# A change to a kernel

A Trainium2 kernel in Tile. Each change is traced through the code before it is run; then its result is given, and at the end why.

## The inputs

From the reference program:

~~~python
D_MODEL = 1024
BATCH = 1
SEQ = 256
DEPTH = 1
N_META = 16
ATTN_HEADS = 4
ATTN_HEAD_DIM = 64
ATTN_VALUE_DIM = 2 * ATTN_HEAD_DIM
ATTN_WIDTH = ATTN_HEADS * ATTN_VALUE_DIM
CONV_WIDTH = D_MODEL - ATTN_WIDTH
CONV_K = 3
MIX_WIDTH = ATTN_WIDTH + CONV_WIDTH
IN_PROJ_WIDTH = 3 * ATTN_WIDTH + 3 * CONV_WIDTH
N_EXPERTS = 16
EC_CAPACITY_FACTOR = 2
D_FF_EXPERT = 2 * D_MODEL
ROPE_THETA = 10000.0
Q_BLOCK = 128
NORM_EPS = 1e-6
N_BRANCHES = 4
BRANCH_WIDTH = 512
D_FF = 4 * D_MODEL
DN_HEADS = 4
DN_HEAD_DIM = 128
DN_CONV = 4
DN_CHUNK = 64
MLA_HEADS = 4
MLA_Q_RANK = 256
MLA_KV_RANK = 128
MLA_NOPE = 128
MLA_ROPE = 64
MLA_V = 128
MLA_QK_DIM = MLA_NOPE + MLA_ROPE
SG_GROUPS = 4
SG_GROUP_DIM = 128
SG_CHUNK = 128
FOX_HEADS = 4
FOX_HEAD_DIM = 128
D_IN = sum(IN_SPLITS)
_drawn_inputs = setup_inputs
def setup_inputs(seed=0):
    out = dict(first_inputs(seed))
    for name, value in second_inputs(seed + 1).items():
        if name != "x":
            out[name + "_2"] = value
    return out
def setup_inputs(seed=0):
    import zlib
    import numpy as np
    out = dict(_drawn_inputs(seed))
    spreads = {}
    factors = {'lambda_q1': 8.0,
     'attn_subln_g': 3.729,
     'ffn_norm_g': 3.964,
     'mla_q_norm_g_2': 6.351,
     'mla_kv_norm_g_2': 3.432,
     'mla_qk_q_g_2': 6.075,
     'mla_qk_k_g_2': 6.016,
     'fox_q_norm_g_2': 4.181,
     'fox_k_norm_g_2': 4.613,
     'dn_out_norm_g_2': 3.466,
     'sg_v_norm_g_2': 4.938,
     'sg_b_s_2': 3.411}
    for name, (base, spread) in spreads.items():
        noise = np.random.default_rng([zlib.crc32(name.encode()), seed]).standard_normal(out[name].shape)
        drawn = base * np.exp(spread * noise) if base else spread * noise
        out[name] = __import__('jax').numpy.asarray(drawn.astype(out[name].dtype))
    for name, factor in factors.items():
        out[name] = (out[name] * factor).astype(out[name].dtype)
    return out
~~~

## The kernel

This version passes the check below. Parts that the changes do not touch are left out, as marked.

~~~python
from contextlib import ExitStack, nullcontext
import numpy as np
import concourse.bass as bass
import concourse.tile as tile
from concourse import mybir
F32 = mybir.dt.float32
F32R = mybir.dt.float32r
BF = mybir.dt.bfloat16
I32 = mybir.dt.int32
AF = mybir.ActivationFunctionType
ALU = mybir.AluOpType
AX = mybir.AxisListType
PSUM = bass.MemoryType.PSUM
EPS = 1e-6
NE = 16
CAP = 34
L1 = 272
TT = ((128, 16), (128, 144), (16, 0))
MR = 48
CONST = {}
def _consts():
    f = np.float32
    out, at = [], 0
    def put(name, a):
        nonlocal at
        a = np.asarray(a, f)
        full = np.zeros((128, a.shape[1]), f)
        full[: a.shape[0]] = a
        CONST[name] = (at, a.shape[1], a.shape[0])
        out.append(full)
        at += a.shape[1]
    i = np.arange(128)
    put("ident", np.eye(128))
    rot = np.zeros((128, 128))
    for b in range(0, 128, 64):
        for j in range(32):
            rot[b + 32 + j, b + j] = -1.0
            rot[b + j, b + 32 + j] = 1.0
    put("rot", rot)
# ... lines 40 to 44 left out
    put("tri", (i[:, None] <= i[None, :]))
    put("ones", np.ones((128, 128)))
    put("iota", np.broadcast_to(np.arange(1, CAP + 1, dtype=f), (128, CAP)))
    return np.concatenate(out, axis=1)
CONSTS1 = _consts()
class Ctx:
    holds = []
def persistent(g, ctx):
    tc, nc = g.tc, g.nc
    g.slots, g.nchunk = [], -1
    g.ws, g.nsplit = [], -1
    g.cst = ctx.enter_context(tc.tile_pool(name="cst", bufs=1))
    g.ident = g.cst.tile([128, 128], F32, name="ident")
# ... lines 58 to 64 left out
def load_ident(g):
    at, n, _ = CONST["ident"]
    g.nc.scalar.dma_start(g.ident, g.I["consts"][:, at : at + n])
def load_const(g, pool, name, tag=None, eng=None):
    at, n, rows = CONST[name]
    t = pool.tile([rows, n], F32, tag=tag or "c_" + name, name="c_" + name)
    (eng or g.nc.sync).dma_start(t, g.I["consts"][:rows, at : at + n])
    return t
class Split:
    def __init__(self, tiles, per, cols):
        self.tiles, self.per, self.cols = tiles, per, cols
    def __getitem__(self, ix):
        p, k = ix[0], ix[1]
        if self.cols:
            lo = ix[2].start
            i = lo // self.per
            return self.tiles[i][p, k, lo - i * self.per : ix[2].stop - i * self.per]
        return self.tiles[k // self.per][(p, k % self.per) + tuple(ix[2:])]
def load(g, src, a, b, loads=1):
    nc = g.nc
    g.nchunk += 1
    pool = g.slots[g.nchunk % len(g.slots)]
    r = pool.tile([128, 2048], F32, tag="raw", name="raw")
    rv = r[:, : a * b].rearrange("p (a b) -> p a b", a=a)
    for i in range(loads):
# ... lines 90 to 98 stand in the diff
    else:
# ... lines 100 to 123 stand in the diff
    r = pool.tile([128, n], F32, tag=tag, name="rs_r")
    ins = nc.vector.tensor_scalar(t[:rows], ss[:rows], 1.0 / width, EPS, op0=ALU.mult, op1=ALU.add)
    nc.gpsimd.tensor_tensor(r[:rows], t[:rows], g.nhalf[:rows, :n], op=ALU.pow)
    return (r, ins) if first else r
def keep_warm(g, n, ins, p):
    z = g.ident.bitcast(BF)
    with g.tc.issue_after(ins.ins):
        for _ in range(n):
            g.nc.tensor.matmul(p[:, :256], z[:, 0:128], z, start=True, stop=True)
def block1(g):
    tc, nc, I = g.tc, g.nc, g.I
    lam_init = 0.8 - 0.6
    tw = dict(reuse_waits="tile")
    p1 = g.cl.enter_context(tc.tile_pool(name="p1", bufs=1))
    cM = ExitStack()
    w = cM.enter_context(tc.tile_pool(name="w_1", bufs=2, side="right"))
    g.ws, g.nsplit = [w], -1
    px = cM.enter_context(tc.tile_pool(name="px", bufs=1, side="right"))
    x2 = p1.tile([MR, 1024], F32, name="x2")
    xin = [g.h[:, 0], g.h[:, 1], x2]
    vec = p1.tile([128, 21], F32, name="vec")
    cw, fg = vec[:, 0:12].rearrange("p (j k) -> p j k", j=3), vec[:, 12:20]
    convh = px.tile([128, 4, L1], F32R, name="convh")
    convl = px.tile([128, 4, L1], F32R, name="convl")
    hT = px.tile([128, 8, L1], F32, name="hT")
    qT = px.tile([128, 4, L1], F32, tag="qT", name="qT")
    kT = px.tile([128, 4, L1], F32, tag="kT", name="kT")
    with ExitStack() as cA:
        sm = cA.enter_context(tc.tile_pool(name="sm1", bufs=4))
        pA = cA.enter_context(tc.tile_pool(name="pA", bufs=1))
        wA = cA.enter_context(tc.tile_pool(name="wA", bufs=2))
        w3 = cA.enter_context(tc.tile_pool(name="w3", bufs=2))
        ps = cA.enter_context(tc.tile_pool(name="psA", bufs=2, space=PSUM))
        pt = cA.enter_context(tc.tile_pool(name="psT", bufs=2, space=PSUM))
        pz = cA.enter_context(tc.tile_pool(name="psZ", bufs=1, space=PSUM))
        pa = cA.enter_context(tc.tile_pool(name="psO", bufs=2, space=PSUM))
# ... lines 160 to 173 stand in the diff
        xh = pA.tile([128, 8, L1], F32R, name="xh")
        xl = pA.tile([128, 8, L1], F32R, name="xl")
        mg = p1.tile([128, 8], F32, name="mg")
        vr = pA.tile([21, 128], F32, name="vr")
        vv = pA.tile([128, 3, 4, 128], F32, name="vv")
        ucv = pA.tile([128, 4, L1 + 2], F32, name="ucv")
        osb = [pA.tile([128, 4, 128], F32, name=f"osb{i}") for i in range(2)]
        osm = pA.tile([128, 128], F32, name="osm")
        R = pA.tile([128, L1], F32, name="R")
        R2 = pA.tile([128, L1], F32, name="R2")
        ones = pA.tile([128, 128], F32, name="ones1")
        zero = wA.tile([128, 128], F32, tag="aT", name="zero")
        nc.vector.memset(zero, 0.0)
        nc.gpsimd.memset(ones, 1.0)
# ... lines 188 to 233 stand in the diff
                    nc.vector.tensor_scalar(
                        dg[i][:rows, :rows], g.ident[:rows, :rows], r[:rows, i : i + 1], None, op0=ALU.mult
                    )
            with tc.issue_after(mm.ins):
                for i, (rows, col) in enumerate(TT):
                    nc.tensor.matmul(p[:, col : col + rows], ones[:rows], dg[i][:rows, :rows], start=True, stop=True)
            nc.vector.tensor_copy(R, p[:, :L1])
            for t in (cos, sin):
                nc.gpsimd.tensor_tensor(t, t, R, op=ALU.mult)
            nc.gpsimd.tensor_tensor(R2, R, R, op=ALU.mult)
            return r
        def rope(dst, p, scale):
            s = w3.tile([128, L1], F32, tag="rs_s", name="rope_s")
            nc.scalar.activation(s, p[:, :L1], AF.Copy, scale=scale)
            rp = pt.tile([128, 512], F32, tag="pt", name="rope_r")
            nc.tensor.matmul(rp[:, :L1], rot, s, start=True, stop=True)
# ... lines 250 to 253 left out
        def softmax_T(s, rows):
# ... lines 255 to 258 left out
            for j in range(2):
                nc.scalar.activation(
                    e[:rows, j], s[:rows, j, :L1], AF.Exp, bias=nm[:rows, j : j + 1], accum_out=sums[:rows, j : j + 1]
# ... lines 262 to 270 left out
            p = pa.tile([128, 512], F32, tag="pt", name="aT_p")
            for kt, (kr, kc) in enumerate(TT):
                nc.tensor.transpose(p[:kr, kt * 128 : kt * 128 + rows], a1[:rows, kc : kc + kr], g.ident[:rows, :rows])
# ... lines 274 to 278 left out
        def attend(h):
            for i, (rows, col) in enumerate(TT[:2]):
                s = pz.tile([128, 2, 512], F32, tag="pz", name="scores")
                for j in range(2):
                    nc.tensor.matmul(
                        s[:rows, j, :L1],
                        qT[64 * j : 64 * j + 64, h, col : col + rows],
                        kT[64 * j : 64 * j + 64, h, :],
# ... lines 287 to 290 left out
                o = pa.tile([128, 512], F32, tag="pt", name="o_p")
                for kt, (kr, kc) in enumerate(TT):
# ... lines 293 to 295 left out
                nc.scalar.activation(osb[i][:, h], o[:rows, :128], AF.Copy)
        def attend_meta():
            s = pz.tile([128, 2, 512], F32, tag="pz", name="scores")
            nc.vector.memset(s[:, :, :L1], 0.0)
            for h in range(4):
                for j in range(2):
                    nc.tensor.matmul(
                        s[32 * h : 32 * h + 16, j, :L1],
                        qT[64 * j : 64 * j + 64, h, 0:16],
                        kT[64 * j : 64 * j + 64, h, :],
# ... lines 306 to 309 left out
            o = pa.tile([128, 512], F32, tag="pt", name="o_p")
            nc.vector.memset(o[:, :128], 0.0)
            for kt, (kr, kc) in enumerate(TT):
# ... lines 313 to 317 left out
            nc.scalar.activation(osm, o[:, :128], AF.Copy)
        def subln(src, n, col, rows):
            sq = wA.tile([128, 4, 128], F32, tag="e", name="osq")[:, :n]
            nc.gpsimd.tensor_tensor(sq, src, src, op=ALU.mult)
            ss = sm.tile([128, 4], F32, tag="oss", name="oss")
            nc.vector.tensor_reduce(ss[:, :n], sq, axis=AX.X, op=ALU.add)
            r = rstd(g, sm, ss[:, :n], 128, n, 128, tag=f"ors{n}")
            nc.vector.tensor_tensor(
                sq, src, r.rearrange("p (h o) -> p h o", o=1).to_broadcast([128, n, 128]), op=ALU.mult
            )
            p = pt.tile([128, 512], F32, tag="pt", name="mixT_p")
            for h in range(n):
                nc.tensor.transpose(p[:, h * 128 : h * 128 + 128], sq[:, h], g.ident)
            pv = p[:, : n * 128].rearrange("p (h t) -> p h t", h=4)[:, :, :rows]
            mh = atth[:, :, col : col + rows]
            nc.scalar.activation(mh, pv, AF.Copy, scale=sub8)
            nc.vector.scalar_tensor_tensor(
                attl[:, :, col : col + rows], pv, sub8, mh.bitcast(F32), op0=ALU.mult, op1=ALU.subtract
            )
        def vblock(b, p):
            s = w3.tile([128, L1], F32, tag="rs_s", name="v_s")
            nc.scalar.activation(s, p[:, :L1], AF.Copy)
            q = pt.tile([128, 512], F32, tag="pt", name="v_p")
            for i, (rows, col) in enumerate(TT):
                nc.tensor.transpose(q[:rows, i * 128 : i * 128 + 128], s[:, col : col + rows], g.ident)
            nc.vector.tensor_tensor(
                vv[:, 0:2, b],
                q[:, 0:256].rearrange("p (a b) -> p a b", a=2),
                r[:, 0:2].rearrange("p (h o) -> p h o", o=1).to_broadcast([128, 2, 128]),
                op=ALU.mult,
# ... lines 348 to 360 stand in the diff
            nc.vector.tensor_copy(vec, p[:, 0:21])
            nc.vector.tensor_scalar(sub8, vec[:, 20:21], 1.0 - lam_init, None, op0=ALU.mult)
            lp = wA.tile([128, 2, 64], F32, tag="e", name="lp")
            nc.vector.tensor_tensor(lp, lamv[:, 0::2], lamv[:, 1::2], op=ALU.mult)
            ls = pA.tile([128, 2], F32, name="ls")
            nc.vector.tensor_reduce(ls, lp, axis=AX.X, op=ALU.add)
            le = pA.tile([128, 2], F32, name="le")
            nc.scalar.activation(le, ls, AF.Exp)
            nc.vector.tensor_tensor(nlam, le[:, 1:2], le[:, 0:1], op=ALU.subtract)
            nc.vector.tensor_scalar(nlam, nlam, -lam_init, None, op0=ALU.add)
        lamv = pA.tile([128, 4, 64], F32, name="lamv")
        kinds = {"q": 0, "k": 512, "v": 1024, "x": 1536, "b": 2048, "c": 2560}
# ... lines 373 to 402 stand in the diff
                    rope(kT[:, b], p, 1.0)
                elif kd == "v":
                    vblock(b, p)
# ... lines 406 to 411 stand in the diff
                    u = ucv[:, b, 1 : L1 + 1]
                    nc.vector.tensor_tensor(u, p[:, :L1], u, op=ALU.mult)
                    nc.gpsimd.tensor_tensor(u, u, R2, op=ALU.mult)
                else:
                    t = w3.tile([128, L1], F32, tag="rs_s", name="cv")
                    nc.scalar.activation(t, ucv[:, b, 0:L1], AF.Copy, scale=cw[:, 0, b : b + 1])
                    for tap in (1, 2):
                        nc.vector.scalar_tensor_tensor(
                            t, ucv[:, b, tap : tap + L1], cw[:, tap, b : b + 1], t, op0=ALU.mult, op1=ALU.add
                        )
                    nc.gpsimd.tensor_tensor(t, t, R, op=ALU.mult)
# ... lines 423 to 433 stand in the diff
    g.Sg = rx.tile([128, 2, 8, 64], F32, name="Sg")
    nc.gpsimd.memset(g.xg, 0.0)
    nc.gpsimd.memset(g.Sg, 0.0)
    g.S = rx.tile([128, 2, 8, CAP], F32R, name="S")
    g.Sm = rx.tile([MR, 8, CAP], F32R, name="Sm")
    g.pos = rx.tile([128, 3, NE], F32, tag="pos", name="pos")
    g.aff = aff = rx.tile([128, 3, NE], F32, tag="aff", name="aff")
    with ExitStack() as c1:
        pB = c1.enter_context(tc.tile_pool(name="pB", bufs=1, **tw))
        po = c1.enter_context(tc.tile_pool(name="psO", bufs=2, space=PSUM, **tw))
        pt = c1.enter_context(tc.tile_pool(name="psR", bufs=4, space=PSUM, **tw))
# ... lines 445 to 447 left out
        nc.vector.tensor_tensor(gw, gw, fg.rearrange("p (k o) -> p k o", o=1).to_broadcast([128, 8, NE]), op=ALU.mult)
        tri = pB.tile([128, 128], BF, name="tri")
        trim = pB.tile([16, MR], BF, name="trim")
        one = pB.tile([128, 128], BF, name="one")
        nc.vector.tensor_copy(tri, trif)
        nc.vector.memset(trim, 0.0)
        nc.vector.tensor_copy(trim[:, 0:16], trif[:16, :16])
        nc.vector.tensor_copy(trim[:, 32:48], trif[:16, :16])
        nc.vector.memset(one, 1.0)
        four = pB.tile([128, NE], F32, name="four")
        nc.vector.tensor_tensor(four, g.ident[:, 0:NE], g.ident[:, 32 : 32 + NE], op=ALU.add)
        for a in (64, 96):
            nc.vector.tensor_tensor(four, four, g.ident[:, a : a + NE], op=ALU.add)
# ... lines 461 to 466 left out
        sqj = pB.tile([128, 256], BF, name="sqj")
        def logits(ds):
            ins = None
            for d in ds[::-1]:
                c = 32 * (d % 4)
                with tc.issue_after(ins.ins) if ins else nullcontext():
                    i = nc.tensor.matmul(lgT[c : c + NE, :L1], gw[:, d], hT[:, d], start=(d < 4), stop=(d > 3))
                ins = ins or i
        for c in range(4):
            cs = slice(c * 256, c * 256 + 256)
            wh, wl = chunk(g, I["w_out"][0][:, cs].rearrange("(k p) f -> p k f", p=128), 8, 256, cols=True)
            for j in range(2):
                d = 2 * c + j
                js = slice(j * 128, j * 128 + 128)
                o = po.tile([128, 512], F32, tag="po", name="wo_p")
                for n, k in enumerate((4, 5, 6, 7, 0, 1, 2, 3)):
                    mh, ml = (atth, attl) if k < 4 else (convh, convl)
                    nc.tensor.matmul(o[:, :L1], wh[:, k, js], mh[:, k % 4], start=(n == 0), stop=False)
                    nc.tensor.matmul(o[:, :L1], wh[:, k, js], ml[:, k % 4], start=False, stop=False)
                    nc.tensor.matmul(o[:, :L1], wl[:, k, js], mh[:, k % 4], start=False, stop=(n == 7))
                nc.vector.tensor_tensor(hT[:, d], o[:, :L1], hT[:, d], op=ALU.add)
            if c:
                logits(((0, 1, 2, 3), (4, 5), (6, 7))[c - 1])
            p = pt.tile([128, 512], F32, tag="pt", name="h_p")
            pm = pt.tile([128, 512], F32, tag="pt", name="hm_p")
            for j in range(2):
                d = 2 * c + j
                hm3 = pB.tile([128, MR], F32, tag="hm3", bufs=2, name="hm3")
                nc.gpsimd.tensor_copy(hm3.rearrange("p (o t) -> p o t", o=3), mb(hT[:, d, 0:16], 3))
                for i, (rows, col) in enumerate(TT[:2]):
                    u = p[:, i * 256 + j * 128 : i * 256 + j * 128 + 128]
                    nc.tensor.transpose(u, hT[:, d, col : col + rows], g.ident)
                nc.tensor.transpose(pm[:MR, j * 128 : j * 128 + 128], hm3, g.ident)
# ... lines 500 to 502 left out
            for i in range(3):
                rows, src = (MR, pm[:MR, :256]) if i == 2 else (128, p[:, i * 256 : i * 256 + 256])
                last = nc.scalar.activation(sqj[:rows], src, AF.Square, accum_out=ss[:rows, i, c : c + 1])
            if c < 3:
                nc.vector.tensor_copy(g.h[:, :, cs], p.rearrange("p (t f) -> p t f", t=2))
                nc.vector.tensor_copy(x2[:, cs], pm[:MR, :256])
        for i, (rows, col) in enumerate(TT):
            ins = nc.tensor.matmul(tok[:rows, i], lgs[:, col : col + rows], four, start=True, stop=True)
        warm(g.W[0], ins)
        cM.close()
        if g.dbg and "h1" in g.dbg:
            nc.sync.dma_start(g.dbg["h1"][0:16], x2[0:16])
# ... lines 515 to 526 left out
        r, ins = rstd(g, pB, ss3, 128, 3, 1024, tag="r3", first=True)
        nc.vector.tensor_reduce(nb, tok, axis=AX.X, op=ALU.max)
        nc.vector.tensor_tensor(z, tok, b3(nb), op=ALU.subtract)
        ins = nc.vector.tensor_tensor(z, z, b3(r), op=ALU.mult)
        with tc.issue_after(ins.ins):
            nc.vector.tensor_copy(g.h[:, :, cs], p.rearrange("p (t f) -> p t f", t=2))
        ins = nc.scalar.activation(aff, z, AF.Exp)
        with tc.issue_after(ins.ins):
            nc.scalar.activation(x2[:, cs], pm[:MR, :256], AF.Copy)
# ... lines 536 to 539 left out
        affT_p = pt.tile([128, 512], F32, tag="pt", name="affT_p")
        for i, (rows, col) in enumerate(TT):
            ins = nc.tensor.transpose(affT_p[:NE, col : col + rows], aff[:rows, i], g.ident[:rows, :rows])
        warm(g.W[1], ins)
        affT = pB.tile([NE, L1], F32, name="affT")
        sel = pB.tile([NE, L1], F32, name="sel")
        selm = pB.tile([NE, MR], F32, name="selm")
        m8 = pB.tile([NE, 8], F32, name="m8")
        for n in range(5):
            src = affT if n else affT_p[:NE, :L1]
            nc.vector.max(m8, src)
# ... lines 551 to 560 stand in the diff
            if i == 2:
                src, rows = selm, MR
            nc.tensor.transpose(p[:rows, i * NE : i * NE + NE], src, g.ident[:NE, :NE])
        st3 = pB.tile([128, 3, NE], BF, name="selT")
        nc.vector.tensor_copy(st3[:MR, 2], p[:MR, 2 * NE : 3 * NE])
        nc.vector.tensor_copy(st3[:, 0:2], p[:, : 2 * NE].rearrange("p (t e) -> p t e", t=2))
        pp = pt.tile([128, 512], F32, tag="pt", name="pos_p")
        nc.tensor.matmul(pp[:MR, 2 * NE : 3 * NE], trim, st3[:16, 2], start=True, stop=True)
        for i in range(2):
# ... lines 570 to 573 left out
            ins = nc.tensor.matmul(o, tri, st3[:, i], start=False, stop=True)
        warm(g.W[2], ins)
        ins = nc.vector.tensor_tensor(
            g.pos[:, 0:2], pp[:, : 2 * NE].rearrange("p (t e) -> p t e", t=2), st3[:, 0:2], op=ALU.mult
        )
        with tc.issue_after(ins.ins):
            nc.vector.tensor_tensor(g.pos[:MR, 2], pp[:MR, 2 * NE : 3 * NE], st3[:MR, 2], op=ALU.mult)
        g.hh, g.hl = [], []
        ph = c1.enter_context(tc.tile_pool(name="hs", bufs=2, side="right", **tw))
        for i in range(2):
            a = rt.tile([128, 1024], F32R, tag=f"hh{i}", name=f"hh{i}")
            b = rt.tile([128, 1024], F32R, tag=f"hl{i}", name=f"hl{i}")
            hs = ph.tile([128, 1024], F32, tag="hs", name="hs")
            with tc.issue_after(late):
                nc.scalar.activation(a, g.h[:, i], AF.Copy, scale=r[:, i : i + 1])
            with tc.issue_after(late):
                nc.scalar.activation(hs, g.h[:, i], AF.Copy, scale=r[:, i : i + 1])
            nc.gpsimd.tensor_tensor(b, hs, a.bitcast(F32), op=ALU.subtract)
            g.hh.append(a)
            g.hl.append(b)
        g.hm = rt.tile([MR, 1024], F32R, tag="hm", name="hm")
        ml = slice(32, 48)
        with tc.issue_after(late):
            nc.scalar.activation(g.hm, x2, AF.Copy, scale=r[:MR, 2:3])
        with tc.issue_after(late):
            nc.scalar.activation(x2[ml], x2[ml], AF.Copy, scale=r[ml, 2:3])
        nc.gpsimd.tensor_tensor(g.hm[ml], x2[ml], g.hm[ml].bitcast(F32), op=ALU.subtract)
def places(g, hf):
    nc = g.nc
    es = slice(hf * 8, hf * 8 + 8)
    io = g.iota.rearrange("p (o c) -> p o c", o=1)
    ps = g.pos[:, :, es].rearrange("p t (e o) -> p t e o", o=1)
    for i in range(3):
        rows = MR if i == 2 else 128
        nc.vector.tensor_tensor(
            g.Sm if i == 2 else g.S[:, i],
            io[:rows].to_broadcast([rows, 8, CAP]),
            ps[:rows, i].to_broadcast([rows, 8, CAP]),
            op=ALU.is_equal,
        )
def weigh(g, hf):
    es = slice(hf * 8, hf * 8 + 8)
    for i in range(2):
        ins = g.nc.gpsimd.tensor_tensor(
            g.Sg[:, i, :, 0:CAP],
            g.S[:, i].bitcast(F32),
            g.aff[:, i, es].rearrange("p (e o) -> p e o", o=1).to_broadcast([128, 8, CAP]),
# ... lines 621 to 623 left out
def gather(g, ps):
    nc = g.nc
    parts = [(h[i], g.S[:, i]) for i in range(2) for h in (g.hh, g.hl)] + [(g.hm, g.Sm)]
    for k in range(8):
        p = ps.tile([128, 512], F32, tag="mt", name="gat_p")
        o = p[:, : 8 * CAP]
        for n, (h, S) in enumerate(parts):
# ... lines 631 to 634 left out
        xg = g.xg[:, k, :, 0:CAP]
        if k % 2:
            nc.scalar.activation(xg, pv, AF.Copy, scale=g.fg[:, k : k + 1])
        else:
            nc.vector.tensor_scalar(xg, pv, g.fg[:, k : k + 1], None, op0=ALU.mult)
def moe(g, pc):
    tc, nc, I = g.tc, g.nc, g.I
    HALF = (slice(0, 64), slice(64, 128))
    with ExitStack() as c:
        wk = c.enter_context(tc.tile_pool(name="wkm", bufs=2))
        ps = c.enter_context(tc.tile_pool(name="psm", bufs=2, space=PSUM))
        def pair(p, x, w, first, last):
            for n in range(2):
                nc.tensor.matmul(p[HALF[n]], x, w[:, n * 512 : n * 512 + 512], start=first, stop=last)
        for e in range(g.NEXP):
            if e == 0:
                places(g, 0)
                gather(g, ps)
                last = weigh(g, 0)
            if e == min(8, g.NEXP - 1):
                with tc.issue_after(last.ins):
                    q2 = params2(g, pc)
            if e == min(10, g.NEXP - 1):
                with tc.issue_after(g.last.ins), tc.issue_after(g.lastv.ins):
                    params2_calc(g, q2, *(ps.tile([128, 512], F32, tag="mt", name="ws_p") for _ in range(2)))
            sT_p = ps.tile([128, 512], F32, tag="mt", name="sT_p")
            for i in range(2):
                for n in range(2):
                    nc.tensor.matmul(
                        sT_p[HALF[n], i * 128 : i * 128 + 128], g.Sg[:, i, e % 8], g.ident, start=True, stop=True
# ... lines 665 to 667 left out
            hT = wk.tile([128, 16, 64], F32, tag="hT", bufs=1, name="hT")
            for fh in range(2):
                for nm, weights in (("g", I["w_gate"]), ("u", I["w_up"])):
                    p = ps.tile([128, 512], F32, tag="p" + nm, bufs=1, name="p" + nm)
                    for kq in range(4):
                        w = load(
# ... lines 674 to 688 left out
                    pt = ps.tile([128, 512], F32, tag="mt", name="gT_p")
                    for j in range(4):
                        js = slice(j * 128, j * 128 + 128)
                        nc.tensor.transpose(pt[:, js], s[:, js], g.ident)
                    if nm == "g":
                        sl = wk.tile([128, 512], F32, tag="sl", name="sl")
                        nc.scalar.activation(sl, pt, AF.Silu)
                    else:
                        h = hT[:, fh * 8 : fh * 8 + 8].rearrange("p (n j) c -> p j n c", n=2)
                        pv, sv = (x.rearrange("p (j n c) -> p j n c", j=4, n=2) for x in (pt, sl))
                        nc.vector.tensor_tensor(h, sv, pv, op=ALU.mult)
            if e == 7:
                places(g, 1)
                gather(g, ps)
                last = weigh(g, 1)
            py = ps.tile([128, 512], F32, tag="py", bufs=2, name="py")
            for q in range(8):
                w = load(g, I["w_down"][0, e, q * 256 : (q + 1) * 256].rearrange("(k p) f -> p k f", p=128), 2, 1024)
                for kk in range(2):
                    K = q * 2 + kk
                    pair(py, hT[:, K], w[:, kk], K == 0, K == 15)
            ys = wk.tile([128, 512], F32, tag="s", name="ys")
            g.last = nc.scalar.activation(ys, py, AF.Copy)
            for i in range(2):
                pn = [ps.tile([128, 512], F32, tag="mt", name="cmb_p") for _ in range(2)]
# ... lines 714 to 722 left out
def _consts2():
    f = np.float32
    out, at = [], 0
    def put(name, a):
        nonlocal at
        a = np.asarray(a, f)
        CONST[name] = (at + CONSTS1.shape[1], a.shape[1], 128)
        out.append(np.broadcast_to(a, (128, a.shape[1])))
        at += a.shape[1]
# ... lines 732 to 747 left out
def params2(g, pool):
    nc, I = g.nc, g.I
    q = Ctx()
    dma = nc.sync.dma_start
    def row(name, src, n):
        t = pool.tile([128, n], F32, name="r_" + name)
        dma(t, src.broadcast_to([128, n]))
        return t
    q.inv = load_const(g, pool, "inv")
    q.tri0 = load_const(g, g.rt, "tri", tag="hh1")
    q.rows = g.rt.tile([98, 128], F32, tag="hl0", name="p_rows")
# ... lines 759 to 761 left out
    def vec(src):
        n = src.shape[0]
        dma(q.rows[q.n : q.n + n], src)
# ... lines 765 to 791 left out
    q.half = pool.tile([128, 2, 128], F32, name="half")
# ... lines 793 to 797 left out
def params2_calc(g, q, pw, pw2):
# ... lines 799 to 801 left out
    nc.tensor.transpose(pw[:, 0:98], q.rows, g.ident[:98, :98])
# ... lines 803 to 805 left out
    for gi in range(4):
        nc.tensor.transpose(pw2[:, gi * 128 : gi * 128 + 128], q.sgw[:, gi], g.ident)
    nc.vector.tensor_tensor(q.wsT, v4(pw2), mb(q.tri0), op=ALU.mult)
    nc.gpsimd.memset(q.half, 0.0)
    for c in range(2):
        nc.gpsimd.memset(q.half[64 * c : 64 * c + 64, c], 1.0)
# ... lines 812 to 820 left out
    c3 = float(np.float32(rest - c2))
    for c in (c1, c2, c3):
# ... lines 823 to 829 left out
def hb(ap, n=4):
    rows = ap.shape[0]
    return ap.rearrange("p (h o) -> p h o", o=1).to_broadcast([rows, n, 128])
def mb(ap, n=4):
    rows, c = ap.shape
    return ap.rearrange("p (o c) -> p o c", o=1).to_broadcast([rows, n, c])
def v4(ap, n=4):
    return ap.rearrange("p (h c) -> p h c", h=n)
BANK = dict(pj="pj", ml="pj", tr="pt", dl="pd", sg="pt", at="pa", ao="pa")
BANK["as"] = "pa"
BANKS = dict(pj=3, pt=2, pd=1, pa=2)
# ... lines 841 to 844 left out
def block2(g, q):
    tc, nc, I = g.tc, g.nc, g.I
    TS = [slice(0, 128), slice(128, 256)]
# ... lines 848 to 851 left out
    with ExitStack() as c0:
        sm = c0.enter_context(tc.tile_pool(name="sm2", bufs=3, **tw))
        raw_pool(g, c0, "raw_2", g.RAW2, side="right", **tw)
        g.ws, g.nsplit = [c0.enter_context(tc.tile_pool(name="w_2", bufs=4, side="right", **tw))], -1
# ... lines 856 to 858 left out
        px = c1.enter_context(tc.tile_pool(name="px2", bufs=1, **tw))
        cP = ExitStack()
        pq = {tag: cP.enter_context(tc.tile_pool(name=tag + "2", bufs=n, space=PSUM)) for tag, n in BANKS.items()}
        def bank(role, name):
            tag = BANK[role]
            return pq[tag].tile([128, 512], F32, tag=tag, name=name)
        xh = px.tile([128, 8, 256], F32R, name="x2h")
        xl = px.tile([128, 8, 256], F32R, name="x2l")
        def to_T(hn, gain, xh, xl, ptp):
            done = []
            for k in range(8):
                p = ptp("nT_p")
                for t in range(2):
                    nc.tensor.transpose(p[:, TS[t]], hn[t][:, k * 128 : (k + 1) * 128], g.ident)
                a = nc.scalar.activation(xh[:, k], p[:, :256], AF.Copy, scale=gain[:, k : k + 1])
                b = nc.vector.scalar_tensor_tensor(
                    xl[:, k], p[:, :256], gain[:, k : k + 1], xh[:, k].bitcast(F32), op0=ALU.mult, op1=ALU.subtract
                )
                done.append((a, b))
# ... lines 878 to 882 left out
        for n in range(2):
            ns = slice(n * 512, n * 512 + 512)
            for t in range(2):
                z = tn.tile([128, 512], BF, tag="z", name="f_z")
                e = nc.vector if n and t else nc.gpsimd
                hold1 = e.tensor_tensor(ys[t][:, ns], g.h[:, t, ns], fg[:, ns], op=ALU.mult)
# ... lines 889 to 895 left out
        hold2 = nc.vector.scalar_tensor_tensor(ms[:, 1], ms[:, 0], EPS, ms[:, 1], op0=ALU.mult, op1=ALU.add)
# ... lines 897 to 907 left out
        hv = {"1": hold1, "2": hold2, "3": hold4, "0": None}
        ha = {"1": getattr(g, "last", None), "2": hold3, "0": None}
        g.holds = [(ha[x], hv[y], nc.vector) for x, y in zip(*str(g.NH).split("9"))]
        to_T(hn, q.n1, xh, xl, lambda nm: bank("tr", nm))
        cN.close()
        W = I["w_in_2"][0]
# ... lines 914 to 931 left out
        def proj_A(col, n, done, ticks=g.TK):
            for c in range(0, n, 256):
                wh, wl = chunk(g, W[:, col + c : col + c + 256].rearrange("(k p) f -> p k f", p=128), 8, 256, cols=True)
                for j in range(2):
                    p = bank("pj", "pA_p")
                    o = p[:, :256]
                    js = slice(j * 128, j * 128 + 128)
# ... lines 939 to 944 left out
        def proj_B(col, n):
            ps = [bank("pj", "pB_p") for _ in range(2)]
            for kh in range(2):
                wh, wl = chunk(
# ... lines 949 to 960 left out
        pm = c1.enter_context(tc.tile_pool(name="mg2", bufs=1))
        mg = pm.tile([128, 8, 256], F32, name="merged")
        at, end = CONST["tri"][0], CONST["inv"][0]
        cs = pm.tile([128, end - at], F32, name="consts")
# ... lines 965 to 970 left out
        pD = c1.enter_context(tc.tile_pool(name="pD", bufs=1))
# ... lines 972 to 978 left out
        def slot(tag, shape, dt=F32):
# ... lines 980 to 987 left out
        def row_rstd(x, n, width, norm):
            sq = junk(width)
# ... lines 990 to 1011 left out
        qT = pD.tile([128, 4, 256], F32, tag="sC", name="dn_qT")
        kT = pD.tile([128, 4, 256], F32, tag="sA", name="dn_kT")
# ... lines 1014 to 1028 left out
        def delta():
# ... lines 1030 to 1042 left out
            for t in range(2):
                nc.tensor.matmul(gp[:, t * 4 : t * 4 + 4], q.bt, gg[:, t], start=True, stop=True)
                nc.tensor.matmul(gp[:, 8 + t * 4 : 12 + t * 4], q.bo, gg[:, t], start=True, stop=True)
                for c in range(2):
                    at = 16 + 8 * t + 4 * c
# ... lines 1048 to 1062 left out
            kd = pD.tile([128, 2, 4, 128], F32, name="kd")
# ... lines 1064 to 1180 left out
            for c in range(4):
# ... lines 1182 to 1208 left out
                for h in range(4):
                    hs = slice(h * 128, h * 128 + 128)
# ... lines 1211 to 1282 left out
        def latent_c():
            ml.cTh = slot("vn", [128, 3, 256], F32R)
            ml.cTl = slot("gu", [128, 3, 256], F32R)
            for t in range(2):
                y = heads("hml", "ml_y").rearrange("p h c -> p (h c)")[:, :384]
                ss = sm.tile([128, 2], F32, tag="ml_ss", name="ml_ss")
                src = abk[t][:, 8:392]
# ... lines 1290 to 1307 left out
        def latent_q():
            ml.qnT = slot("fq", [128, 4, 256])
            ml.qrT = slot("fB0", [128, 2, 256])
            wh, wl = chunk(g, I["mla_w_uq_2"][0].rearrange("(k p) f -> p k f", p=128), 2, 768)
# ... lines 1312 to 1332 left out
        def latent_k():
# ... lines 1334 to 1336 left out
            wh, wl = chunk(g, I["mla_w_ukv_2"][0].rearrange("(k p) f -> p k f", p=128), 1, 1024)
            for t in range(2):
# ... lines 1339 to 1353 left out
                sq = junk(128)
# ... lines 1355 to 1382 left out
        def fox_qk(col, dst, gn):
            ps = proj_B(col, 512)
# ... lines 1385 to 1390 left out
        def fox_v():
            ps = proj_B(4552, 256)
            for t in range(2):
                nc.scalar.activation(fx.v[:, t, 0:2], v4(ps[t][:, :256], 2), AF.Copy)
            ps = proj_B(4808, 260)
# ... lines 1396 to 1430 left out
        def spatial_v():
            sg.v = slot("vn", [128, 2, 4, 128])
            ps = proj_B(3016, 512)
# ... lines 1434 to 1476 left out
        def merge(br, a, b):
            bh, bl = br
            def branch(i, dq):
                wh, wl = chunk(
                    g, I["w_branch_2"][0, i, :, dq * 256 : dq * 256 + 256].rearrange("(k p) f -> p k f", p=128), 4, 256, cols=True
                )
                for j in range(2):
                    js = slice(j * 128, j * 128 + 128)
# ... lines 1485 to 1536 left out
        bb = new_branch()
# ... lines 1538 to 1540 left out
        ps = proj_B(1536, 512)
# ... lines 1542 to 1559 left out
        pj = c4.enter_context(tc.tile_pool(name="pj4", bufs=4 - g.PT, space=PSUM))
        ptn = c4.enter_context(tc.tile_pool(name="pt4", bufs=g.PT, space=PSUM))
        with ExitStack() as c3:
            po = c3.enter_context(tc.tile_pool(name="po", bufs=1, space=PSUM))
            acc = [[po.tile([128, 512], F32, name=f"wo2_{t}{n}") for n in range(2)] for t in range(2)]
            for kc in range(4):
                wh, wl = chunk(
                    g, I["w_out_2"][0, kc * 256 : kc * 256 + 256].rearrange("(k p) f -> p k f", p=128), 2, 1024
                )
                order = [(t, n, kk) for kk in range(2) for t in range(2) for n in range(2)]
# ... lines 1570 to 1586 left out
        if True:
# ... lines 1588 to 1593 left out
                keep_warm(g, g.W[4], ins, ptn.tile([128, 512], F32, tag="pt", name="warm"))
            done = to_T(
                [g.h[:, t] for t in range(2)], q.n2, fh, fl, lambda nm: ptn.tile([128, 512], F32, tag="pt", name=nm)
# ... lines 1597 to 1601 left out
            def ff1(f):
                wh, wl = chunk(g, I["w_ff1_2"][0, :, f * 256 : f * 256 + 256].rearrange("(k p) f -> p k f", p=128), 8, 256, cols=True)
                hs = []
                for j in range(2):
                    js = slice(j * 128, j * 128 + 128)
# ... lines 1607 to 1621 left out
            hs = ff1(0)
# ... lines 1623 to 1632 left out
            for f in range(16):
# ... lines 1634 to 1636 left out
                wh, wl = chunk(g, I["w_ff2_2"][0, f * 256 : f * 256 + 256].rearrange("(k p) f -> p k f", p=128), 2, 1024)
                order = [(j, t, n) for j in range(2) for t in range(2) for n in range(2)]
# ... lines 1639 to 1648 left out
                hs = nxt
# ... lines 1650 to 1654 left out
def body(tc, I, out, dbg=None, hin=None, nexp=NE, N1=12, N2=4, N3=2, W=1445102400, NH=112290033, HF=24, PT=2, LEAD=2, NA=0, TK=3, FP=1, SB=2, RAW2=3, H1=1, W0=16060600):
# ... lines 1656 to 1658 left out
    g.NH, g.HF, g.PT, g.LEAD, g.NA, g.TK, g.FP, g.first = NH, HF, PT, LEAD, NA, TK, FP, None
    g.tc, g.nc, g.I, g.out, g.dbg, g.NEXP, g.BRB = tc, tc.nc, I, out, dbg, nexp, 1
# ... lines 1661 to 1696 left out
def kernel(**inputs):
# ... lines 1698 to 1700 left out
    arrays, I = {}, {}
    for name in _INS + ["consts"]:
        a = CONSTS if name == "consts" else np.ascontiguousarray(inputs[name])
        arrays[f"in_{name}_dram"] = a
        I[name] = nc.dram_tensor(f"in_{name}_dram", a.shape, mybir.dt.from_np(a.dtype), kind="ExternalInput").ap()
# ... lines 1706 to 1710 left out
~~~

## The check

Each version is built for the chip and then run in the instruction-level simulator with its race detector on. The run must end, and the outputs must be finite and agree with the reference within bounds. A version can fail by a data race, a semaphore race, a deadlock, NaN or inf, wrong values, a read of memory that it has not written, or a refusal by the build. The simulator fills memory that was never written with NaN and refuses most reads of bytes that still belong to an earlier tile. Tile gives a tile its slot at its first write; tiles of one tag take their slots in the order in which the code first writes them, while other ready work may be reordered; a deadlock over slots is found when the kernel is built.

## Change 1, to the kernel above

~~~diff
--- before.py
+++ after.py
@@ -90,9 +90,8 @@
         ks = slice(i * a // loads, (i + 1) * a // loads)
         nc.sync.dma_start(rv[:, ks], src[:, ks])
     return rv
-def chunk(g, src, a, b, cols=False, loads=1):
-    nc = g.nc
-    rv = load(g, src, a, b, loads)
+def chunk(g, src, a, b, cols=False, rv=None):
+    rv = load(g, src, a, b) if rv is None else rv
     if cols:
         n, per = 2, b // 2
         xs = [rv[:, :, i * per : i * per + per] for i in range(2)]
@@ -100,24 +99,21 @@
         per = max(1, a // 2)
         n = a // per
         xs = [rv[:, i * per : i * per + per] for i in range(n)]
-    hs, ls = [], []
-    for x in xs:
-        aa, bb = x.shape[1], x.shape[2]
-        g.nsplit += 1
-        w = g.ws[g.nsplit % len(g.ws)]
-        h = w.tile([128, 1024], F32R, tag="wh", name="wh")[:, : aa * bb].rearrange("p (a b) -> p a b", a=aa)
-        l = w.tile([128, 1024], F32R, tag="wl", name="wl")[:, : aa * bb].rearrange("p (a b) -> p a b", a=aa)
-        ha, hv, ve = g.holds.pop(0) if g.holds else (None, None, nc.vector)
-        with g.tc.issue_after(ha.ins) if ha else nullcontext():
-            if ha == hv != None:
-                nc.vector.tensor_copy(h, x)
-            else:
-                g.lastw = nc.scalar.activation(h, x, AF.Copy)
-        with g.tc.issue_after(hv.ins) if hv else nullcontext():
-            ve.tensor_tensor(l, x, h.bitcast(F32), op=ALU.subtract)
-        hs.append(h)
-        ls.append(l)
+    hs, ls = zip(*(split(g, x)[:2] for x in xs))
     return Split(hs, per, cols), Split(ls, per, cols)
+def split(g, x):
+    nc = g.nc
+    aa, bb = x.shape[1], x.shape[2]
+    g.nsplit += 1
+    w = g.ws[g.nsplit % len(g.ws)]
+    h = w.tile([128, 1024], F32R, tag="wh", name="wh")[:, : aa * bb].rearrange("p (a b) -> p a b", a=aa)
+    l = w.tile([128, 1024], F32R, tag="wl", name="wl")[:, : aa * bb].rearrange("p (a b) -> p a b", a=aa)
+    ha, hv, ve = g.holds.pop(0) if g.holds else (None, None, nc.vector)
+    with g.tc.issue_after(ha.ins) if ha else nullcontext():
+        a = nc.scalar.activation(h, x, AF.Copy)
+    with g.tc.issue_after(hv.ins) if hv else nullcontext():
+        b = ve.tensor_tensor(l, x, h.bitcast(F32), op=ALU.subtract)
+    return h, l, a, b
 def rstd(g, pool, ss, rows, n, width, tag="rs", first=False):
     nc = g.nc
     t = pool.tile([128, n], F32, tag=tag + "t", name="rs_t")
@@ -160,14 +156,18 @@
         mgr = wA.tile([8, 128], F32, tag="aT", name="mgr")
         load_ident(g)
         nc.sync.dma_start(xin[0], I["x"][0, 0:128])
+        nc.scalar.dma_start(x2[0:16], I["meta_tokens"])
+        nc.sync.dma_start(xin[1], I["x"][0, 128:256])
         nc.scalar.dma_start(mgr, I["mix_norm_g"][0].rearrange("(k p) -> k p", p=128))
-        nc.sync.dma_start(xin[1], I["x"][0, 128:256])
-        nc.scalar.dma_start(x2[0:16], I["meta_tokens"])
+        w_in = I["w_in"][0].rearrange("(k p) f -> p k f", p=128)
+        w0 = load(g, w_in[:, :, 0:256], 8, 256, 2)
+        w1 = load(g, w_in[:, :, 512:768], 8, 256)
+        c3 = pA.tile([128, 128 + 2 * L1], F32, name="c3")
+        at = CONST["rot"][0]
+        nc.sync.dma_start(c3, I["consts"][:, at : at + 128 + 2 * L1])
         gw = p1.tile([128, 8, NE], F32, name="gw")
-        nc.scalar.dma_start(gw, I["w_router"][0].rearrange("(k p) e -> p k e", p=128))
-        trif = load_const(g, p1, "tri", eng=nc.scalar)
-        g.iota = load_const(g, p1, "iota", eng=nc.scalar)
-        c3 = pA.tile([128, 128 + 2 * L1], F32, name="c3")
+        trif = p1.tile([128, 128], F32, name="c_tri")
+        g.iota = p1.tile([128, CAP], F32, name="c_iota")
         rot, cos, sin = c3[:, 0:128], c3[:, 128 : 128 + L1], c3[:, 128 + L1 :]
         sub8 = pA.tile([128, 1], F32, name="sub8")
         nlam = pA.tile([128, 1], F32, name="nlam")
@@ -188,46 +188,72 @@
         nc.gpsimd.memset(ucv[:, :, 0:1], 0.0)
         nc.gpsimd.memset(ucv[:, :, L1 + 1 :], 0.0)
         zp = pz.tile([128, 2, 512], F32, tag="pz", name="ptx")
-        pk = [pool.tile([128, 512], F32, tag="pt", name="ptx") for pool in (pt, pt, pa, pa)]
-        pk += [zp[:, 0], zp[:, 1]] + [ps.tile([128, 512], F32, tag="ps", name="ptx") for _ in range(2)]
+        pk = [ps.tile([128, 512], F32, tag="ps", name="ptx") for _ in range(2)]
+        pk += [pool.tile([128, 512], F32, tag="pt", name="ptx") for pool in (pt, pt, pa, pa)]
+        pk += [zp[:, 0], zp[:, 1]]
         for _ in range(g.W0[0]):
             nc.tensor.matmul(pk[7][:, :256], zero.bitcast(BF)[:, :128], zero.bitcast(BF), start=True, stop=True)
+        sq = pA.tile([128, 1024], BF, name="sqx")
+        ssx = pA.tile([128, 3], F32, name="ssx")
+        nc.gpsimd.memset(ssx, 0.0)
+        sq0 = nc.scalar.activation(sq, xin[0], AF.Square, accum_out=ssx[:, 0:1])
+        def turn(i):
+            rows, col = TT[i]
+            for k in range(8):
+                nc.tensor.transpose(
+                    pk[k][:, col : col + rows], xin[i][:rows, k * 128 : (k + 1) * 128], g.ident[:rows, :rows]
+                )
+        turn(0)
         pm = pk[6]
         mgt = nc.tensor.transpose(pm[:, 504:512], mgr, g.ident[:8, :8])
         nc.vector.tensor_copy(mg, pm[:, 504:512])
-        sq = pA.tile([128, 1024], BF, name="sqx")
-        ssx = pA.tile([128, 3], F32, name="ssx")
-        nc.gpsimd.memset(ssx, 0.0)
-        nc.scalar.activation(sq, xin[0], AF.Square, accum_out=ssx[:, 0:1])
-        for i, (rows, col) in ((0, TT[0]), (2, TT[2])):
-            for k in range(8):
-                with tc.issue_after(mgt.ins):
-                    nc.tensor.transpose(
-                        pk[k][:, col : col + rows], xin[i][:rows, k * 128 : (k + 1) * 128], g.ident[:rows, :rows]
-                    )
-        rows, col = TT[1]
-        for k in range(8):
-            nc.tensor.transpose(pk[k][:, col : col + rows], xin[1][:, k * 128 : (k + 1) * 128], g.ident)
-            a = nc.scalar.activation(xh[:, k], pk[k][:, :L1], AF.Copy, scale=mg[:, k : k + 1])
-            lastl = nc.vector.scalar_tensor_tensor(
+        turn(2)
+        turn(1)
+        last = sq0, None
+        def one_after(eng, fn):
+            nonlocal last
+            with tc.issue_after(last[eng].ins) if last[eng] else nullcontext():
+                ins = fn()
+            last = (ins, last[1]) if eng == 0 else (last[0], ins)
+        def xsplit(k):
+            one_after(0, lambda: nc.scalar.activation(xh[:, k], pk[k][:, :L1], AF.Copy, scale=mg[:, k : k + 1]))
+            one_after(1, lambda: nc.vector.scalar_tensor_tensor(
                 xl[:, k], pk[k][:, :L1], mg[:, k : k + 1], xh[:, k].bitcast(F32), op0=ALU.mult, op1=ALU.subtract
-            )
-            if k == 3:
-                ins, g.holds = lastl, [(a, None, nc.gpsimd)]
-        g.holds.append((ins, ins, nc.vector))
-        last = a, lastl
+            ))
+        def keep(k):
+            if k % 2:
+                one_after(1, lambda: nc.vector.tensor_copy(hT[:, k], pk[k][:, :L1]))
+            else:
+                one_after(0, lambda: nc.scalar.activation(hT[:, k], pk[k][:, :L1], AF.Copy))
+        def wsplit(i):
+            nonlocal last
+            g.holds = [(last[0], last[1], nc.vector)]
+            h, l, a, b = split(g, w0[:, 4 * i : 4 * i + 4])
+            last = a, b
+            return h, l
+        for k in (0, 1, 2, 3):
+            xsplit(k)
+        w0a = wsplit(0)
+        for k in (0, 1):
+            keep(k)
+        for k in (4, 5, 6, 7):
+            xsplit(k)
+        w0b = wsplit(1)
+        w0 = Split([w0a[0], w0b[0]], 4, False), Split([w0a[1], w0b[1]], 4, False)
+        def square(i):
+            rows = TT[i][0]
+            one_after(0, lambda: nc.scalar.activation(
+                sq[:rows], xin[i][:rows], AF.Square, accum_out=ssx[:rows, i : i + 1]
+            ))
         def token_norm(mm):
-            with tc.issue_after(last[0].ins):
-                for i in (1, 2):
-                    rows = TT[i][0]
-                    ins = nc.scalar.activation(sq[:rows], xin[i][:rows], AF.Square, accum_out=ssx[:rows, i : i + 1])
-            with tc.issue_after(ins.ins):
-                for k in (6, 0, 2, 4):
-                    nc.scalar.activation(hT[:, k], pk[k][:, :L1], AF.Copy)
+            keep(2)
+            keep(3)
+            square(1)
+            square(2)
+            for k in (5, 7, 4, 6):
+                keep(k)
             p = pt.tile([128, 512], F32, tag="pt", name="R_p")
             with tc.issue_after(last[1].ins):
-                for k in (7, 1, 3, 5):
-                    nc.vector.tensor_copy(hT[:, k], pk[k][:, :L1])
                 r = rstd(g, pA, ssx, 128, 3, 1024, tag="rx")
                 dg = [wA.tile([128, 128], F32, tag=t, name="r_dg") for t in ("e", "e", "aT")]
                 for i, (rows, col) in enumerate(TT):
@@ -348,13 +374,16 @@
             )
             nc.vector.tensor_scalar(vv[:16, 2, b], q[:16, 256:384], r[:16, 2:3], None, op0=ALU.mult)
         def small_loads():
-            at = CONST["rot"][0]
-            nc.sync.dma_start(c3, I["consts"][:, at : at + 128 + 2 * L1])
             nc.sync.dma_start(vr[0:12], I["conv_w"][0].rearrange("j (k p) -> (j k) p", p=128))
             nc.sync.dma_start(vr[12:20], I["ffn_norm_g"][0].rearrange("(k p) -> k p", p=128))
             nc.sync.dma_start(vr[20:21], I["attn_subln_g"])
             for i, n in enumerate(("lambda_q1", "lambda_k1", "lambda_q2", "lambda_k2")):
                 nc.sync.dma_start(lamv[:, i], I[n].broadcast_to([128, 64]))
+        def late_loads():
+            nc.sync.dma_start(gw, I["w_router"][0].rearrange("(k p) e -> p k e", p=128))
+            for t, n in ((trif, "tri"), (g.iota, "iota")):
+                at, cols, rows = CONST[n]
+                nc.sync.dma_start(t, I["consts"][:rows, at : at + cols])
         def small_math():
             p = pt.tile([128, 512], F32, tag="pt", name="vec_p")
             nc.tensor.transpose(p[:, 0:21], vr, g.ident[:21, :21])
@@ -373,30 +402,40 @@
         order = [(kd, hf) for hf in range(2) for kd in "qkv"] + [(kd, hf) for hf in range(2) for kd in "cxb"]
         for kd, hf in order:
             base = kinds[kd] + hf * 256
-            first = (kd, hf) == order[0]
-            wh, wl = chunk(
-                g,
-                I["w_in"][0][:, base : base + 256].rearrange("(k p) f -> p k f", p=128),
-                8,
-                256,
-                cols=not first,
-                loads=2 if first else 1,
-            )
-            if first:
+            nth = order.index((kd, hf))
+            if nth == 0:
+                wh, wl = w0
+                pq = [ps.tile([128, 512], F32, tag="ps", name="proj_p") for _ in range(2)]
+                for half in range(2):
+                    for w, x in ((wh, xh), (wh, xl), (wl, xh)):
+                        for j in range(2):
+                            for k in range(4 * half, 4 * half + 4):
+                                ins = nc.tensor.matmul(
+                                    pq[j][:, :L1], w[:, k, j * 128 : j * 128 + 128], x[:, k],
+                                    start=(k == 0 and w is wh and x is xh), stop=(k == 7 and w is wl),
+                                )
+                r = token_norm(ins)
+            else:
+                wh, wl = chunk(g, w_in[:, :, base : base + 256], 8, 256, cols=True, rv=w1 if nth == 1 else None)
+            if nth == 3:
                 small_loads()
-            if (kd, hf) == order[1]:
+            if nth == 4:
+                late_loads()
+            if nth == 2:
                 small_math()
             for j in range(2):
                 b = hf * 2 + j
-                p = ps.tile([128, 512], F32, tag="ps", name="proj_p")
-                js = slice(j * 128, j * 128 + 128)
-                terms = [(k, w, x) for k in range(8) for w, x in ((wh, xh), (wh, xl), (wl, xh))]
-                if first:
-                    terms.sort(key=lambda t: (t[1] is wl, t[2] is xl))
-                for n, (k, w, x) in enumerate(terms):
-                    ins = nc.tensor.matmul(p[:, :L1], w[:, k, js], x[:, k], start=(n == 0), stop=(n == 23))
-                if first and j == 0:
-                    r = token_norm(ins)
+                if nth == 0:
+                    p = pq[j]
+                else:
+                    p = ps.tile([128, 512], F32, tag="ps", name="proj_p")
+                    js = slice(j * 128, j * 128 + 128)
+                    for k in range(8):
+                        for w, x in ((wh, xh), (wh, xl), (wl, xh)):
+                            nc.tensor.matmul(
+                                p[:, :L1], w[:, k, js], x[:, k], start=(k == 0 and x is xh and w is wh),
+                                stop=(k == 7 and w is wl),
+                            )
                 if kd == "q":
                     rope(qT[:, b], p, 0.125)
                 elif kd == "k":
@@ -406,6 +445,11 @@
                     attend(b)
                     if b == 3:
                         attend_meta()
+                        atth = px.tile([128, 4, L1], F32R, tag="qT", name="atth")
+                        attl = px.tile([128, 4, L1], F32R, tag="kT", name="attl")
+                        subln(osm.rearrange("p (o c) -> p o c", o=1), 1, 0, 16)
+                        for i in range(2):
+                            subln(osb[i], 4, TT[i][1], 128)
                 elif kd == "c":
                     nc.scalar.activation(ucv[:, b, 1 : L1 + 1], p[:, :L1], AF.Copy)
                 elif kd == "x":
@@ -423,11 +467,6 @@
                     nc.vector.tensor_tensor(t, p[:, :L1], t, op=ALU.mult)
                     nc.scalar.activation(convh[:, b], t, AF.Copy)
                     nc.vector.tensor_tensor(convl[:, b], t, convh[:, b].bitcast(F32), op=ALU.subtract)
-        atth = px.tile([128, 4, L1], F32R, tag="qT", name="atth")
-        attl = px.tile([128, 4, L1], F32R, tag="kT", name="attl")
-        subln(osm.rearrange("p (o c) -> p o c", o=1), 1, 0, 16)
-        for i in range(2):
-            subln(osb[i], 4, TT[i][1], 128)
     g.nslot2 and raw_pool(g, g.cl, "raw_l", g.nslot2, **tw)
     g.rx = rx = g.cl.enter_context(tc.tile_pool(name="rx", bufs=1, **tw))
     g.xg = rx.tile([128, 8, 8, 64], F32, name="xg")
@@ -551,10 +590,8 @@
             if n == 4:
                 nc.vector.memset(m8[:, CAP - 32 :], -1.0)
             nc.vector.match_replace(affT, m8, src, -1.0)
-        nc.vector.tensor_scalar(sel, affT, 0.0, None, op0=ALU.is_lt)
-        nc.vector.tensor_scalar(
-            selm.rearrange("p (o t) -> p o t", o=3), mb(affT[:, 0:16], 3), 0.0, None, op0=ALU.is_lt
-        )
+        nc.scalar.activation(sel, affT, AF.Relu, scale=-1.0)
+        nc.scalar.activation(selm.rearrange("p (o t) -> p o t", o=3), mb(affT[:, 0:16], 3), AF.Relu, scale=-1.0)
         p = pt.tile([128, 512], F32, tag="pt", name="sel_p")
         for i, (rows, col) in enumerate(TT):
             src = sel[:, col : col + rows]
~~~

### Trace

1. The hunks in order.
   - `chunk` loses `loads`, gains `rv`, and its inner loop becomes `split`. The `ha == hv` branch and `g.lastw` go.
   - Early DMAs are reordered. `w0` and `w1` are loaded first, `c3` is loaded at once, and `trif`, `g.iota` and `gw` become bare tiles.
   - `pk` is reordered over the pools ps, pt, pa, pz. `turn`, `one_after`, `xsplit`, `keep`, `wsplit` and `square` replace the old x path, and `token_norm` is rewritten.
   - `small_loads` loses `c3`, and `late_loads` is new.
   - The projection loop uses `nth`, with `pq` for the first trip.
   - `atth`/`attl` and the `subln` calls move into the loop.
   - `sel`/`selm` become Relu on ScalarE.

2. `split` and `w0`. `w0[:, 4*i : 4*i+4]` is [128, 4, 256], 1024 elements, which fits the [128, 1024] tiles. `Split(..., 4, False)` with k = 0, 3, 4, 7 gives tile 0 row 0, tile 0 row 3, tile 1 row 0, tile 1 row 3. Tags `wh` and `wl` have two slots, so w0a and w0b fill them, and the split of `w1` waits for the first half's matmuls, traced earlier. In block2, NH = 112290033 gives the pairs (1,0), (1,0), (2,3), (2,3), that is hold3 with hold4. Whether a left-out line reads `g.lastw` cannot be told from the print.

3. PSUM slots. Is there a cycle at `pq`? `pk[0]` and `pk[1]` hold both ps slots. Their readers are `xsplit(0)`, `xsplit(1)`, `keep(0)` and `keep(1)`, all written before `pq`. `R_p` needs the pt slot of `pk[2]`, whose last reader `keep(2)` opens `token_norm`, and `rope_r` follows `keep(3)`. The chains of `one_after` run forward in code order on each engine. No cycle is seen.

4. Accumulation in the first trip. For j = 0 the first matmul is k = 0 with wh, xh, so start is true once. In half 1 the last is k = 7 with wl, so stop is true once; 24 terms are covered. `pq[0]` and `pq[1]` are separate tiles and so separate banks. By the Trainium skill's PSUM page, a first matmul clears written-bits only in its own bank and quadrants, so the interleaved groups stay apart. The later trips start at k = 0 and stop at k = 7, which is right.

5. `hT` coverage: `keep` runs for 0, 1, then 2, 3, then 5, 7, 4, 6, which is all eight. `ssx` is zeroed by `nc.gpsimd.memset(ssx, 0.0)` before column 0, and columns 1 and 2 come from `square(1)` and `square(2)`, with `rstd` reading afterwards. The transpose of `mgr` lands in columns 504 to 511 of `pk[6]`, clear of 0 to 271.

6. Moved loads: who writes each tile before its first read? `c3` is written by the sync DMA before the loop, and `rope` and `token_norm` read it later. `trif`, `g.iota` and `gw` are written in `late_loads` at nth 4. Their printed readers are in the router section and `places`, after the loop. CONST gives `tri` 128 columns and `iota` CAP columns, matching the tile shapes.

7. `small_loads` and `small_math`: does the load still come before the math? The trips are nth 0 = (q,0), 1 = (k,0), 2 = (v,0), 3 = (q,1), 4 = (k,1), 5 = (v,1), and then the conv groups.
   - The old code called `small_loads()` on the first trip and `small_math()` when `(kd, hf) == order[1]`, which is nth 1. Load preceded math.
   - The new code reads `if nth == 3: small_loads()` and `if nth == 2: small_math()`. On trip 0 neither runs, on trip 1 neither, on trip 2 the math is issued, and on trip 3 the loads are issued.
   - `small_math` does `nc.tensor.transpose(p[:, 0:21], vr, g.ident[:21, :21])` and `nc.vector.tensor_tensor(lp, lamv[:, 0::2], lamv[:, 1::2], op=ALU.mult)`.
   - The writers of `vr` are `vr[0:12]`, `vr[12:20]` and `vr[20:21]` in `small_loads`; those of `lamv` are the four broadcast DMAs there. No other printed line writes either tile, and no memset of them is printed.

8. Can the scheduler put the loads ahead of the transpose? Dependencies follow the traced order. At the transpose `vr` has no earlier write, so there is nothing to depend on, and the later DMA becomes a write that must follow the read. The slot itself comes with the first write, so the read touches a tile with no bytes of its own. Every schedule therefore has the transpose, and the product of `lamv`, on memory that was never written. In value terms those bytes are NaN, and `vec`, `sub8`, `nlam`, `cw` and `fg` would carry them to attention, convolution and the gather; but the read itself comes first.

9. The rest, briefly. `atth` takes tag `qT` after `attend(3)` and `attend_meta`, whose reads of `qT` and `kT` are the last, so the slot is free. The `osb` heads 0 to 3 and `osm` are filled by then. Relu with scale -1.0 maps the marked -1.0 to 1.0 and nonnegative affinities to 0, which agrees with `is_lt`; reading a broadcast and writing SBUF is legal for ScalarE.

10. Weighing. The PSUM reordering, the early weight split and the selection by Relu hold on the printed lines. The swap of `small_math` at nth 2 with `small_loads` at nth 3 is certain on every schedule and is met in the third projection trip, before any output. The forecast is a read of never-written memory, `vr` first, then `lamv`; NaN in an output would be only its consequence.

Verdict before the run: it reads memory that it has not written, or goes out of bounds (chance of passing: 3 in 100).

### Result

The version read memory that it had not written, or went out of bounds.

~~~text
RuntimeError: Attempt to read data for sbuf tensor lamv_222 (id: 44) accessed memory that's uninitialized
~~~

## Trying a fix

Step 7 found this fault: `lamv_222` is the `lamv` that `small_math()` reads at nth 2, before `small_loads()` writes it at nth 3. The loads must precede the math, which must stay before `attend` at nth 2; nth 1 supplies that for `vr` too.

~~~diff
--- before.py
+++ after.py
@@ -418,5 +418,5 @@
             else:
                 wh, wl = chunk(g, w_in[:, :, base : base + 256], 8, 256, cols=True, rv=w1 if nth == 1 else None)
-            if nth == 3:
+            if nth == 1:
                 small_loads()
             if nth == 4:
~~~

With the loads traced at nth 1, the transpose of `vr` and the product of `lamv` depend on their DMAs, and `nlam`, `sub8` and `vec` still come at nth 2. No tile is added. The `late_loads` tiles are written at nth 4, before their printed readers. The risk is a fault in the parts after nth 2 that the stop may have hidden, such as the moved `subln` calls; it looks small. Chance of passing: 90 in 100.

The patched version passed the check.

The run confirms the order of load and use; the patched version was not run on a chip. The patch cures the fault and gives up only the change's place for the loads: in code order they now stand before the weight load of nth 2. That the math "must stay before `attend`" rests on left-out lines, since no printed line of `attend` reads `nlam`.

## Why change 1 failed

The deciding rule is the check's own: a version can fail by a read of memory that it has not written, and Tile's dependencies follow the order in which the code is traced. Before the change, `small_loads()` ran on the first trip and `small_math()` at `order[1]`, so each read had an earlier DMA to wait for.

By the code a chip would be harmed too (not run): the product and the transpose would take whatever bytes lay there.

The trace in hindsight. Step 7 decided it, with the trips counted correctly.

Step 10 is false in "`vr` first, then `lamv`": the message names `lamv`. Step 8 is false in "a tile with no bytes of its own": the message refuses a read of an SBUF tensor with an id, whose memory is "uninitialized". Its main point, that the later DMA must follow the read, stands. Step 1 is inexact in "`w0` and `w1` are loaded first": in the diff the DMAs of the identity, `x`, `meta_tokens` and `mix_norm_g` stand before them; nothing in the verdict rests on it.

The patched version differs only in the call of `small_loads()`, so the other parts of the change passed the check with it. Step 2 left open whether a left-out line reads `g.lastw`; the patched version does not set it in `split` either, and passed. No second fault showed.

To carry over. When a write or a read of a tile is moved, confirm that each read is traced after a write of the bytes that it reads, since the dependency follows that order; in an unrolled loop, list the trips to see it.
